# A change to a kernel

A Trainium2 kernel in raw Bass. Each change is traced through the code before it is run; then its result is given, and at the end why.

## The inputs

From the reference program:

~~~python
D_MODEL = 1024
BATCH = 1
SEQ = 256
DEPTH = 2
CHUNK = 64
Q_BLOCK = 128
P_DIM = 256
MLA_HEADS = 8
MLA_NOPE = 64
MLA_ROPE = 32
MLA_V = 64
Q_LORA = 256
KV_LORA = 256
ROPE_BASE = 10000.0
SB_HEADS = 8
SB_DIM = 64
FOX_HEADS = 16
FOX_DIM = 64
D_FF = ((-(-8 * D_MODEL // 3)) + 255) // 256 * 256
DEEPNORM_ALPHA = (2.0 * DEPTH) ** 0.25
DEEPNORM_BETA = (8.0 * DEPTH) ** -0.25
N_EVEN = (DEPTH + 1) // 2
N_ODD = DEPTH // 2
IN_A = Q_LORA + KV_LORA + MLA_ROPE
IN_B = 3 * SB_HEADS * SB_DIM
IN_C = 3 * FOX_HEADS * FOX_DIM + FOX_HEADS
MIX_A = MLA_HEADS * MLA_V + SB_HEADS * SB_DIM
MIX_C = FOX_HEADS * FOX_DIM
DEPTH_2 = 1
D_MIX = D_MODEL
RET_HEADS = 4
RET_DK = 128
RET_DV = 128
RET_CHUNK = 128
NSA_HEADS = 8
NSA_KV_GROUPS = 2
NSA_HPG = NSA_HEADS // NSA_KV_GROUPS
NSA_DH = 64
CMP_LEN = 32
CMP_STRIDE = 16
CMP_HID = 256
SEL_BLOCK = 64
SEL_TOPN = 16
WINDOW = 512
FORCED_SCORE = 1e9
ROPE_THETA = 10000.0
PEER_HEADS = 8
PEER_NKEYS = 128
PEER_TOPK = 16
PEER_DQ = 256
def setup_inputs(seed=0):
    out = dict(first_inputs(seed))
    for name, value in second_inputs(seed + 1).items():
        if name != "x":
            out[name + "_2"] = value
    return out
def setup_inputs(seed=0):
    import zlib
    import numpy as np
    out = dict(_drawn_inputs(seed))
    spreads = {}
    factors = {'a_q_norm': 8.0,
     'a_kv_norm': 8.0,
     'ple_b_gate': 8.0,
     'b_ada_2': 3.448,
     'g_norm_mix_2': 8.0,
     'pe_cmp_k_2': 8.0,
     'pe_cmp_v_2': 8.0,
     'w_cmp_k1_2': 3.569,
     'b_cmp_k1_2': 8.0,
     'w_cmp_k2_2': 3.546,
     'b_cmp_v1_2': 40.966,
     'g_norm_ffn_2': 7.647,
     'g_norm_final_2': 7.789}
    for name, (base, spread) in spreads.items():
        noise = np.random.default_rng([zlib.crc32(name.encode()), seed]).standard_normal(out[name].shape)
        drawn = base * np.exp(spread * noise) if base else spread * noise
        out[name] = __import__('jax').numpy.asarray(drawn.astype(out[name].dtype))
    for name, factor in factors.items():
        out[name] = (out[name] * factor).astype(out[name].dtype)
    return out
~~~

## The kernel

This version passes the check below. Parts that the changes do not touch are left out, as marked.

~~~python
from contextlib import ExitStack
import numpy as np
import concourse.bass as bass
from concourse import mybir
F32 = mybir.dt.float32
F32R = mybir.dt.float32r
U32 = mybir.dt.uint32
ALU = mybir.AluOpType
ACT = mybir.ActivationFunctionType
AX = mybir.AxisListType
ENG = mybir.EngineType
P = 128
S = 256
NT = S // P
D = 1024
KD = D // P
HALF = 512
# ... lines 18 to 20 left out
NH = 8
DH = 64
# ... lines 23 to 32 left out
FIRST = 36
TB = 4
# ... lines 35 to 43 left out
EARLY = {}
# ... lines 45 to 64 left out
    def did(self, instruction):
        instruction.then_inc(self.sem, 1)
        self.n += 1
        return (self.sem, self.n)
    def wait(self, *results):
        for r in results:
            if r is None:
                continue
            sem, value = r
            if self.seen.get(id(sem), 0) < value:
                self.e.wait_ge(sem, value)
                self.seen[id(sem)] = value
def build(nc, a, out):
# ... lines 78 to 80 left out
    T, C, V, G = pe.e, act.e, dve.e, pool.e
# ... lines 82 to 88 left out
    def sb(stack, name, shape, dt=F32):
        return stack.enter_context(nc.sbuf_tensor(name, shape, dt))
    def load(engine, dst, src, name):
        sem = nc.alloc_semaphore(f"ld_{name}")
        engine.dma_start(dst, src).then_inc(sem, 16)
        return (sem, 16)
    banks = base.enter_context(nc.psum_tensor("bank", [P, 8 * HALF], F32))
    bank = [banks[:, i * HALF:(i + 1) * HALF] for i in range(8)]
    keep = sb(base, "keep", [P, KEEP["_size"]])
    vec = sb(base, "vec", [P, VEC["_size"]])
    x = sb(base, "x", [P, NT, D])
    xs = sb(base, "xs", [P, KD, 2, S], F32R)
    xh, xl = xs[:, :, 0, :], xs[:, :, 1, :]
# ... lines 102 to 107 left out
    ident = keep[:, slice(*KEEP["ident"])]
    iota = keep[:, slice(*KEEP["iota"])]
    ones = keep[:, slice(*KEEP["ones"])]
# ... lines 111 to 119 left out
        src = stream[bass.ds(q, 1)].rearrange("a p n -> (a p) n")
# ... lines 121 to 131 left out
    def split_low(q, i=None, low=V):
# ... lines 133 to 135 left out
        low.tensor_tensor(wl[q % AHEAD][:, :], ring[slot][:, :], wh[q % AHEAD][:, :],
                          ALU.subtract).then_inc(s_low, 1)
# ... lines 138 to 163 left out
        n = len(held_pieces())
        held["from"] = None
        for _ in range(n):
            ada_step()
    def mm3(o, left, right, start, stop):
# ... lines 169 to 186 stand in the diff
                    first_token["done"] = pe.did(last)
            return last
        return step(products, hold=hold, meantime=meantime)
    def no_need(k):
        pass
    def project(left, nk, dst, width=HALF, need=no_need, hold=False, by_token=False):
        if width == HALF:
            for j in range(nk // 2):
                done = two_k(dst, j, nk, left, need_x if left[0] is xh else need, hold and 2 * j + 2 == nk,
                             by_token and 2 * j + 2 == nk)
            return done
        def products(h, l):
            for k in range(nk):
                for t in range(NT):
                    ts = slice(t * P, (t + 1) * P)
                    last = mm3(dst[t], (left[0][:, k, ts], left[1][:, k, ts]),
# ... lines 203 to 205 left out
    def feature_piece(dst, low=V):
        def products(h, l):
            for k in range(KD):
                need_x(k)
                last = mm3(dst, (h[:, k * P:(k + 1) * P], l[:, k * P:(k + 1) * P]),
                           (xh[:, k, :], xl[:, k, :]), k == 0, k == KD - 1)
# ... lines 212 to 218 left out
    def ada_now():
# ... lines 220 to 225 left out
        if n >= 1:
# ... lines 227 to 229 left out
            ada["done"].append(dve.did(V.tensor_tensor_reduce(
                out=t[:, :], in0=t[:, :], in1=ada["silu_c"][:, :], scale=1.0, scalar=0.0,
# ... lines 232 to 236 left out
    def turn_halves(src, dst_banks, first, second):
        out = []
        for t, normed in ((0, first), (1, second)):
            for k in range(KD):
                pe.wait(normed[k // 4])
                last = T.transpose(dst_banks[k // 2][:, (k % 2) * S + t * P:(k % 2) * S + (t + 1) * P],
                                   src[:, t, k * P:(k + 1) * P], ident)
                if t == 1 and k % 2:
                    out.append(pe.did(last))
        return out
    def split_banks(banks, turned, gain, bias, tmp, lows):
# ... lines 248 to 254 stand in the diff
                act.wait(g)
                g = act.did(C.activation(tmp[:, k + 1, :], banks[j][:, S:2 * S], ACT.Identity, bias=bias(k + 1),
                                         scale=gain(k + 1)))
                act.wait(g)
                src = tmp[:, k:k + 2, :]
                highs.append((act.did(C.activation(xh[:, 2 * j:2 * j + 2, :], src, ACT.Copy)), src))
# ... lines 261 to 269 stand in the diff
                    if q + 1 < pos["q"]:
                        split_high(q + 1 + AHEAD)
        held_over()
    def rsqrt(dst, src, eps_added):
        pool.wait(eps_added)
        return pool.did(G.tensor_tensor(dst, src, nhalf[:, 0:src.shape[1]], ALU.pow))
# ... lines 276 to 279 left out
    def residual_half(z, st, g, t, y, src):
        V.wait_ge(*y)
        gs = slice(g * HALF, (g + 1) * HALF)
        m = dve.did(V.scalar_tensor_tensor(z[:, t, gs], x[:, t, gs], ALPHA, src[:, :], ALU.mult, ALU.add))
        V.wait_ge(*m)
        return dve.did(V.bn_stats(st[:, t, g, :], z[:, t, gs]))
    def token_scale(st, t, stats_done):
# ... lines 287 to 291 left out
        return pool.did(G.tensor_tensor(ln_rstd[:, t:t + 1], ln_var[:, t:t + 1], nhalf[:, 0:1], ALU.pow))
    def layer_norm(z, st, first, y, src, turn_banks, g, b, lows, meanwhile=None):
        r0 = token_scale(st, 0, residual_half(z, st, 1, 0, first, src[0]))
        split_high(held["from"] + AHEAD)
        if meanwhile:
            meanwhile()
        s1 = residual_half(z, st, 1, 1, y, src[1])
# ... lines 299 to 305 stand in the diff
        for gs in (slice(0, HALF), slice(HALF, D)):
            n1.append(dve.did(V.tensor_scalar(z[:, 1, gs], z[:, 1, gs], ln_mv[:, 1, 0:1], ln_rstd[:, 1:2],
                                              ALU.subtract, ALU.mult)))
# ... lines 309 to 315 stand in the diff
        sv0, src = rms["sv0"], ss[:, :, 0]
        V.wait_ge(*squared)
        if n > 1:
            m = dve.did(V.tensor_reduce(sv0[:, :], ss[:, :, 0:n], AX.X, ALU.add))
            V.wait_ge(*m)
            src = sv0[:, :]
        rms["first"] = dve.did(V.tensor_scalar(sv0[:, :], src, 1.0 / D, 1e-6, ALU.mult, ALU.add))
        rms["powers"] = {}
    def rms_token(ss, n, t, squared):
        V.wait_ge(*rms["first"])
        V.wait_ge(*squared)
        e = dve.did(V.scalar_tensor_tensor(rms["sv"][:, t:t + 1], ss[:, t, n:n + 1], 1.0 / D, rms["sv0"][:, t:t + 1],
                                           ALU.mult, ALU.add))
        G.wait_ge(*e)
        rms["powers"][t] = pool.did(G.tensor_tensor(rms["rr"][:, t:t + 1], rms["sv"][:, t:t + 1], nhalf[:, 0:1], ALU.pow))
    def x_block(t, g, r):
        gs = slice(g * HALF, (g + 1) * HALF)
        m = dve.did(V.tensor_tensor(x[:, t, gs], z[:, t, gs], rows[:, r, gs], ALU.mult))
        V.wait_ge(*m)
        return dve.did(V.tensor_tensor(x[:, t, gs], x[:, t, gs], rows[:, r + 1, gs], ALU.add))
    def rope(dst, src, cos, sin, h, d, scope_tiles, ready, free=None):
# ... lines 337 to 343 left out
        dve.wait(*ready, free)
# ... lines 345 to 348 left out
        return pool.did(G.tensor_tensor(dst, tav, tbv, ALU.add)), m
# ... lines 350 to 356 left out
    def apart(v, ts, lo=0, n=None):
        return v[:, ts, lo * P:(v.shape[2] if n is None else (lo + n) * P)].rearrange("p t (h d) -> p t h d", d=P)[:, :, :, 0:DH]
    def zero_between(v):
        return pool.did(G.memset(v[:, :, :].rearrange("p t (h d) -> p (t h) d", d=P)[:, :, DH:P], 0.0))
    def value_pair(v, s, h):
        c0 = h * P - (h % 2) * DH
        return v[:, s, c0:c0 + P]
    def values_T(o, w, v, first=True, last=True):
        T.matmul(o, v[0], w[:, 0:S], start=first, stop=False, skip_group_check=True)
# ... lines 366 to 371 stand in the diff
        hi = act.did(C.activation(xh[:, 2 * j:2 * j + 2, :], src, ACT.Copy))
        dve.wait(hi)
        operand["ready"][j] = dve.did(V.tensor_tensor(xl[:, 2 * j:2 * j + 2, :], src, xh[:, 2 * j:2 * j + 2, :],
                                                      ALU.subtract))
    def softmax_stream(units, mask, scale, scores, turns, outs, taken, give, masked, fill, opened=None, closing=None,
# ... lines 377 to 385 left out
        expd, normed, turned, moved, valued = {}, {}, {}, {}, {}
# ... lines 387 to 400 left out
        for st in range(len(units) + 3):
            u = st
            if u < len(units):
                _, q, k, v, gate, _, _, ready = units[u]
                b = scores[u % 2]
                pe.wait(masked.get(u - 2), *ready())
# ... lines 407 to 410 left out
                masked[u] = dve.did(V.scalar_tensor_tensor(sc[u % 2][:, :], b[:, 0:384], scale, mask,
# ... lines 412 to 415 left out
                act.wait(mx, turned.get(u - 3))
                C.activation(pr[u % 3][:, 0:P], sc[u % 2][:, 0:P], ACT.Exp, bias=nm[:, u, 0:1],
                             accum_out=sums[:, u, 0:1])
                expd[u] = act.did(C.activation(pr[u % 3][:, P:384], sc[u % 2][:, P:384], ACT.Exp,
                                               bias=nm[:, u, 1:2], accum_out=sums[:, u, 1:2]))
# ... lines 421 to 423 left out
            if 0 <= u < len(units):
# ... lines 425 to 428 left out
                turned[u] = pe.did(last)
                lane = dve if u % 2 else act
                lane.wait(turned[u], valued.get(u - 2))
# ... lines 432 to 440 left out
            if 0 <= u < len(units):
                h, _, _, v, _, first, last_of_head, _ = units[u]
                b = outs[h // 4 % len(outs)]
                T.wait_ge(*moved[u])
                if h % 4 == 0 and first:
# ... lines 446 to 448 left out
                valued[u] = pe.did(values_T(head_region(b, h), pt[u % 2], v, h % 2 == 0 and first and not opened,
# ... lines 450 to 454 left out
    def pair_turn(dst, src, ready, banks, scale=1.0, lane=None):
        done = {}
        for j in range(len(src) // 2):
            b = banks[j % len(banks)]
            pe.wait(*ready, done.get(j - len(banks)))
            for kk in range(2):
                for t in range(NT):
                    s = src[2 * j + kk](t)
                    last = T.transpose(b[0:s.shape[1], kk * S + t * P:kk * S + (t + 1) * P], s, ident)
# ... lines 464 to 466 left out
            if lane is dve:
                V.wait_ge(*tr)
                done[j] = dve.did(V.tensor_copy(dst[0:rows, 2 * j:2 * j + 2, :], src_))
            else:
                C.wait_ge(*tr)
                done[j] = act.did(C.activation(dst[0:rows, 2 * j:2 * j + 2, :], src_, ACT.Copy, scale=scale))
# ... lines 473 to 475 left out
    def cst(nm_, lo=0, n=None):
        b0, e0 = EARLY[nm_]
        return con[:, b0 + lo:(e0 if n is None else b0 + lo + n)]
    layers = ExitStack()
    rows = sb(layers, "rows", [P, 5, D])
    ada["tile"] = [sb(layers, f"ada{i}", [P, D]) for i in range(2)]
    ada["sem"] = [nc.alloc_semaphore(f"ada_landed{i}") for i in range(2)]
    ada["silu_c"] = sb(layers, "silu_c", [P, D])
    ada["done"] = []
    xt_f = sb(layers, "x_feature_major", [P, KD, S])
    z = sb(layers, "z", [P, NT, D])
    ln_mv = sb(layers, "ln_mv", [P, NT, 2])
    ln_var = sb(layers, "ln_var", [P, NT])
    ln_rstd = sb(layers, "ln_rstd", [P, NT])
    ln_nbias = sb(layers, "ln_nbias", [P, 1])
# ... lines 491 to 510 left out
    for j in range(KD // 2):
        js = slice(2 * j, 2 * j + 2)
        act.wait(ld_xt[j])
        hi = act.did(C.activation(xh[:, js, :], xt_f[:, js, :], ACT.Copy))
        dve.wait(hi)
        operand["ready"].append(dve.did(V.tensor_tensor(xl[:, js, :], xt_f[:, js, :], xh[:, js, :], ALU.subtract)))
# ... lines 517 to 520 left out
    def load_behind(used, dst, src, nm_):
        G.wait_ge(s_used, used)
        return load(G, dst, src, nm_)
    def load_tables(used, first, after):
        lo, hi = EARLY[first][0], EARLY[after][0] if after else EARLY["_size"]
        return load_behind(used, con[:, lo:hi], a["early"][:, lo:hi], f"tables_{first}")
    ld_rope = load_tables(1, "cos_a", "chunked")
    later = {}
    def mixer_a():
# ... lines 530 to 542 left out
        cn = sb(scope, "c_n", [P, NT, HALF])
# ... lines 544 to 551 left out
        rt = [sb(scope, f"rope_a{i}", [P, HALF]) for i in range(2)]
# ... lines 553 to 556 left out
        pool.wait(operand["ready"][KD // 2 - 1])
# ... lines 558 to 603 left out
        turned = []
# ... lines 605 to 611 left out
        for k in range(4):
            dve.wait(turned[k // 2])
# ... lines 614 to 616 left out
        hi = act.did(C.activation(ch[:, :, :], cT, ACT.Copy))
        V.wait_ge(*hi)
# ... lines 619 to 713 left out
        def sb_values(h):
            T.wait_ge(*weighed[h])
            if h % 4 == 0:
                pe.wait(operand["ready"][2 + h // 4 - 1] if h else sv_in)
# ... lines 718 to 740 left out
    def mixer_c(st, norm):
# ... lines 742 to 759 left out
        def give(j, b, done):
            src = b[:, :].rearrange("p (a t) -> p a t", a=2)
            C.wait_ge(*done)
            hi = act.did(C.activation(mh[:, 2 * j:2 * j + 2, :], src, ACT.Copy))
            V.wait_ge(*hi)
# ... lines 765 to 782 left out
        def head_piece(kind, m, b):
            dst = qT if kind == "q" else kT
# ... lines 785 to 875 left out
    def ffn(st, scope, layer):
# ... lines 877 to 883 left out
        def wide(g, k, h, l):
            ks = slice(k * P, (k + 1) * P)
            T.matmul(g[:, :], h[:, ks], xs[:, k, :, :].rearrange("p a t -> p (a t)"), start=k == 0, stop=False,
                     skip_group_check=True)
            return T.matmul(g[:, 0:S], l[:, ks], xh[:, k, :], start=False, stop=k == KD - 1, skip_group_check=True)
# ... lines 889 to 897 left out
        def tile(u, i):
# ... lines 899 to 904 left out
            for piece, g in ((0, ga), (1, gb)):
# ... lines 906 to 916 left out
                elif piece == 0:
# ... lines 918 to 942 left out
            V.tensor_tensor(lrow, hf[u % 3][:, :], hrow, ALU.subtract).then_inc(s_gate, 1)
# ... lines 944 to 948 left out
        for u in range(9):
# ... lines 950 to 956 left out
            elif u == 4:
# ... lines 958 to 960 left out
                p_ready = dve.did(V.tensor_tensor(pll[:, :, :], pf[:, :, :], phh[:, :, :], ALU.subtract))
# ... lines 962 to 978 left out
        y = project((hh, hl), KF, sums[0:2], need=gated_in)
        for t in range(NT):
            residual_half(z, st, 0, t, y, sums[t])
        y = project((hh, hl), KF, sums[2:4], need=gated_in, hold=True, by_token=True)
# ... lines 983 to 989 left out
    def ple(scope, layer, p_in, product0, ss):
        u = sb(scope, f"ple_u{layer}", [P, NT, D])
        sig, done, ready = {}, {}, []
        def gate_sum(g, t, y):
            gs = slice(g * HALF, (g + 1) * HALF)
            V.wait_ge(*y)
            b = dve.did(V.tensor_tensor(u[:, t, gs], GATES[g][t][:, :], rows[:, 4, gs], ALU.add))
            C.wait_ge(*b)
            sig[t, g] = act.did(C.activation(u[:, t, gs], u[:, t, gs], ACT.Sigmoid))
        def gated(g, t, y, between=None):
            gs = slice(g * HALF, (g + 1) * HALF)
            V.wait_ge(*sig[t, g])
            V.wait_ge(*y)
            m = dve.did(V.tensor_tensor(u[:, t, gs], u[:, t, gs], PROJS[g][t][:, :], ALU.mult))
# ... lines 1004 to 1006 left out
            done[t, g] = dve.did(V.tensor_tensor(x[:, t, gs], x[:, t, gs], u[:, t, gs], ALU.add))
        def square(g, t):
            gs = slice(g * HALF, (g + 1) * HALF)
            C.wait_ge(*done[t, g])
            return act.did(C.activation(z[:, t, gs], x[:, t, gs], ACT.Square, accum_out=ss[:, t, g:g + 1]))
        def turn_half(g):
            out = []
            for t in range(NT):
                T.wait_ge(*done[max(t, 1 - g), g])
                for k in range(4):
                    last = T.transpose(LAST[2 * g + k // 2][:, (k % 2) * S + t * P:(k % 2) * S + (t + 1) * P],
                                       x[:, t, (4 * g + k) * P:(4 * g + k + 1) * P], ident)
                    if t == 1 and k % 2:
                        out.append(pe.did(last))
            return out
        def split_half(g, turned):
            his = []
            for j in range(2):
                src = LAST[2 * g + j][:, :].rearrange("p (a t) -> p a t", a=2)
                js = slice(4 * g + 2 * j, 4 * g + 2 * j + 2)
                C.wait_ge(*turned[j])
                his.append(act.did(C.activation(xh[:, js, :], src, ACT.Copy)))
            for j in range(2):
                src = LAST[2 * g + j][:, :].rearrange("p (a t) -> p a t", a=2)
                js = slice(4 * g + 2 * j, 4 * g + 2 * j + 2)
                V.wait_ge(*his[j])
                ready.append(dve.did(V.tensor_tensor(xl[:, js, :], src, xh[:, js, :], ALU.subtract)))
# ... lines 1034 to 1040 left out
        for j in range(3):
            two_k(GATES[0], j, KD, (xh, xl), need_x, meantime=lambda y, j=j: x_block(j % 2, j // 2, 2))
        two_k(GATES[0], 3, KD, (xh, xl), need_x, meantime=first_sums)
        two_k(GATES[1], 0, KD, (xh, xl), need_x, meantime=first_gated)
        two_k(GATES[1], 1, KD, (xh, xl), need_x)
# ... lines 1046 to 1048 left out
        two_k(GATES[1], 2, KD, (xh, xl), need_x)
# ... lines 1050 to 1053 left out
        y = two_k(GATES[1], 3, KD, (xh, xl), need_x, hold=True, by_token=True)
# ... lines 1055 to 1058 left out
        gate_sum(1, 1, y)
        if layer == 0:
            split_high(held["from"] + AHEAD)
            gated(1, 0, first_token["done"])
            gated(1, 1, y1)
# ... lines 1064 to 1069 stand in the diff
        else:
            rms_begin(ss, 1, s_)
            gated(1, 0, first_token["done"])
            s0 = square(1, 0)
            gated(1, 1, y1, lambda: rms_token(ss, 1, 0, s0))
# ... lines 1075 to 1082 left out
    def load_rows(lo, hi, read):
        G.wait_ge(*read)
        return load(G, rows[:, lo:hi, :], a["rows1"][lo:hi].unsqueeze(0).broadcast_to([P, hi - lo, D]), f"rows1_{lo}")
    ada["next"] = None
    for layer in range(2):
# ... lines 1088 to 1090 left out
        def norm1(first, y, src, layer=layer, st=st):
# ... lines 1092 to 1095 left out
            layer_norm(z, st, first, y, src, bank[4:8], f"ln1_g{layer}", f"ln1_b{layer}", (3,) if layer == 0 else (-1, 3))
        if layer == 1:
            mixer_c(st, norm1)
        else:
# ... lines 1100 to 1102 left out
            y = project((xh, xl), KD, bank[0:2])
            for t in range(NT):
                residual_half(z, st, 0, t, y, bank[t])
            y = project((xh, xl), KD, bank[2:4], hold=True, by_token=True)
# ... lines 1107 to 1111 left out
        first, y, sums, p_in = ffn(st, scope, layer)
# ... lines 1113 to 1117 left out
        layer_norm(z, st, first, y, sums[2:4], sums, f"ln2_g{layer}", f"ln2_b{layer}", (0, 1), meanwhile)
        ada["of"] = (0, 1)
        ss = sb(scope, f"rms_ss{layer}", [P, NT, 4])
        ple(scope, layer, p_in, product["ple"], ss)
        if layer == 0:
            release()
            scope.close()
# ... lines 1125 to 1131 stand in the diff
        for gs in (slice(0, HALF), slice(HALF, D)):
# ... lines 1133 to 1139 stand in the diff
        split_banks(banks, turned, lambda k: gains[:, which * KD + k:which * KD + k + 1],
                    lambda k: mod[:, shift + k:shift + k + 1], tmp, (0, 1) if which == 0 else (3,))
    def diagonals(dg, col):
        for k in range(KD):
            d_ = dve.did(V.tensor_scalar(dg[:, k, :], ident, mod[:, col + k:col + k + 1], None, ALU.mult))
        return d_
    def row_of(row, dg, ready):
        T.wait_ge(*ready)
# ... lines 1148 to 1152 left out
        for g in range(2):
            c = act.did(C.activation(row[:, g * HALF:(g + 1) * HALF], bank[6 + g][:, :], ACT.Copy))
# ... lines 1155 to 1160 left out
    ga1_row = sb(scope, "ga1", [P, D])
    row_diag = sb(scope, "row_diag", [P, KD, P])
    ss2 = sb(scope, "rms_ss2", [P, NT, 4])
    inner = ExitStack()
    QC = 256
    rtab = [sb(inner, f"rope_n{i}", [P, HALF]) for i in range(2)]
    rot = [sb(inner, f"rotated{i}", [P, NT, QC]) for i in range(4)]
    rv = sb(inner, "rv", [P, NT, HALF])
    rg = sb(inner, "rg", [P, NT, HALF])
    rmix = sb(inner, "ret_mix", [P, NT, HALF])
    kdup = {n: sb(inner, f"kdup_{n}", [P, NT, 2, 2, DH]) for n in ("kc", "vc", "ks", "kw")}
# ... lines 1172 to 1177 left out
    nqT = sb(inner, "nqT", [P, NH // 2, S])
    kTz = {n: sb(inner, f"kT_{n}", [P, 2, 2, S]) for n in ("ks", "kw")}
# ... lines 1180 to 1210 left out
    for n in ("ks", "kw"):
        kz_zero = pool.did(G.memset(kTz[n][:, :, :, :], 0.0))
    V.memset(nh8[:, :], -0.5)
    for n in ("kc", "vc"):
        V.memset(shifted[n][DH:P, :, S - 1:S], 0.0)
    read, added, turned_in = {}, {}, {}
# ... lines 1217 to 1226 stand in the diff
                           k == 0 and (t == 0 or two_banks), k == KD - 1)
                if by_token and t == 0 and kk == 3:
                    first_token["done"] = pe.did(last)
            return last
        return step(products, hold=by_token, meantime=meantime)
    def both(b):
        quarter(b, (xh, xl), 0, need_x)
        return quarter(b, (xh, xl), 4, need_x)
    def by_token(b):
        return b[:, :].rearrange("p (t c) -> p t c", t=NT)
    def rope_quarter(n, b, h, d, kind, y):
        hd = d // 2
        src = by_token(b)[:, :, 0:h * d].rearrange("p t (h d) -> p t h d", h=h)
# ... lines 1240 to 1243 left out
        dve.wait(added.get("last"))
        V.tensor_tensor(ta, src, cos.broadcast_to([P, NT, h, d]), ALU.mult)
        V.tensor_tensor(tb[:, :, :, 0:hd], src[:, :, :, hd:d], sin[:, :, :, 0:hd].broadcast_to([P, NT, h, hd]), ALU.mult)
        read[n] = dve.did(V.tensor_tensor(tb[:, :, :, hd:d], src[:, :, :, 0:hd],
                                          sin[:, :, :, hd:d].broadcast_to([P, NT, h, hd]), ALU.mult))
        G.wait_ge(*read[n])
        return ta, tb
    def rotated_quarter(n, b, h, d, kind, y, r, free=None):
        rope_quarter(n, b, h, d, kind, y)
        pool.wait(free)
        added[n] = added["last"] = pool.did(G.tensor_tensor(rot[r][:, :, :].rearrange("p t c -> p (t c)"), rtab[0][:, :],
                                                            rtab[1][:, :], ALU.add))
    def turn_quarter(n, r, b, dst, free):
        pe.wait(added[n], free)
        for kk in range(2):
            for t in range(NT):
                last = T.transpose(b[:, kk * S + t * P:kk * S + (t + 1) * P], rot[r][:, t, kk * P:(kk + 1) * P], ident)
        tr = pe.did(last)
        C.wait_ge(*tr)
        turned_in[n] = act.did(C.activation(dst, b[:, :].rearrange("p (a t) -> p a t", a=2), ACT.Copy))
    def turn_key(n, b, ready, free):
        pe.wait(ready, free)
# ... lines 1266 to 1271 left out
        turned_in[n] = act.did(C.activation(kT[n][:, :, :], b[:, :].rearrange("p (a t) -> p a t", a=2), ACT.Copy))
    def turn_shifted(n, b, ready, free):
        pe.wait(ready, free)
# ... lines 1275 to 1281 left out
        turned_in[n] = act.did(C.activation(shifted[n][DH:P, :, 0:S - 1],
                                            b[DH:P, :].rearrange("p (a t) -> p a t", a=2)[:, :, 1:S], ACT.Copy))
    def turn_key_apart(n, b, ready, free):
        pe.wait(ready, free)
        for g in range(2):
            for t in range(NT):
                last = T.transpose(b[:, g * S + t * P:g * S + (t + 1) * P],
                                   kdup[n][:, t, g, :, :].rearrange("p a d -> p (a d)"), ident)
        tr = pe.did(last)
        C.wait_ge(*tr)
        act.wait(kz_zero)
        even = act.did(C.activation(kTz[n][0:DH, 0, :, :], b[0:DH, :].rearrange("p (a t) -> p a t", a=2), ACT.Copy))
        V.wait_ge(*even)
        dve.wait(kz_zero)
        turned_in[n] = dve.did(V.tensor_copy(kTz[n][DH:P, 1, :, :], b[DH:P, :].rearrange("p (a t) -> p a t", a=2)))
    def doubled(n, ta, tb, i):
# ... lines 1298 to 1301 left out
        added[n] = added["last"] = k_
    def windows_sum(n, pe_name, free=None):
        V.wait_ge(*turned_in[n])
        dve.wait(free)
        for g in range(2):
            sv_ = shifted[n][:, g, :].rearrange("p (c w) -> p w c", w=16)
            for half in range(2):
                added["sum", n] = dve.did(V.tensor_tensor(
                    win[:, 8 * half:8 * half + 8, g, :], sv_[:, 0:16:2, half:half + NCB],
                    vcol(pe_name, 8 * half, 8).unsqueeze(2).broadcast_to([P, 8, NCB]), ALU.add))
    def windows_high(n):
        C.wait_ge(*added["sum", n])
        added["high", n] = act.did(C.activation(whole[n][:, :, :, :], win[:, :, :, :], ACT.Copy))
    def windows_low(n):
# ... lines 1316 to 1332 stand in the diff
        vdup = act.did(C.activation(kdup["vc"][:, t, :, :, :],
# ... lines 1334 to 1340 stand in the diff
    act.wait(read["kw"])
    vw_in = act.did(C.activation(nvw[:, :, :, DH:P], by_token(bank[4])[:, :, P:QC].rearrange("p t (g d) -> p t g d", g=2), ACT.Copy))
    turn_shifted("vc", bank[2], vdup, read["kcs"])
    f = feature_piece(bank[5][:, 0:S])
    C.wait_ge(*f)
    sg_ = act.did(C.activation(gt_f[:, :], bank[5][0:3 * NH, 0:S], ACT.Sigmoid))
    windows_sum("vc", "pe_v")
    windows_high("vc")
# ... lines 1349 to 1358 stand in the diff
    td = pe.did(last)
    C.wait_ge(*td)
    for t in range(NT):
        gd = act.did(C.activation(gt[:, t, :].rearrange("p (b h) -> p b h", b=3),
                                  bank[5][:, S + t * 32:S + t * 32 + 3 * NH].rearrange("p (h b) -> p b h", b=3), ACT.Copy))
# ... lines 1364 to 1366 left out
    def give(j, b, done):
        src = b[:, :].rearrange("p (a t) -> p a t", a=2)
        C.wait_ge(*done)
        hi = act.did(C.activation(mh[:, 2 * j:2 * j + 2, :], src, ACT.Copy))
        V.wait_ge(*hi)
        split_mix[j] = dve.did(V.tensor_tensor(ml[:, 2 * j:2 * j + 2, :], src, mh[:, 2 * j:2 * j + 2, :], ALU.subtract))
        return split_mix[j]
    def cmp_piece(n, i, b):
        if i == 0:
            pe.wait(added["win", n])
        def products(h, l):
            for kk in range(4):
                k = 4 * i + kk
                cs = slice(kk * CMPH, (kk + 1) * CMPH)
# ... lines 1381 to 1388 left out
    def cmp_hidden(n, bias, b):
# ... lines 1390 to 1395 left out
        for m in range(2):
            src = b[:, S + m * 32:S + m * 32 + 2 * NCB].rearrange("p (g c) -> p g c", g=2)
            if n == "kc":
                last = act.did(C.activation(hid[:, m, :, :], src, ACT.Gelu_apprx_tanh, bias=vcol(bias, m)))
            else:
                for g in range(2):
                    last = act.did(C.activation(hidv[:, m, g, :, 0:NCB], src[:, g, :].unsqueeze(1).broadcast_to([P, 4, NCB]),
                                                ACT.Gelu_apprx_tanh, bias=vcol(bias, m)))
# ... lines 1404 to 1417 left out
    def cmp_keys(b):
# ... lines 1419 to 1424 left out
        for odd in range(2):
            r_ = slice(odd * DH, (odd + 1) * DH)
            cmp_in["k"] = act.did(C.activation(kc_pair[r_, :, odd, :], b[r_, 384:384 + 2 * NCB].rearrange("p (g c) -> p g c", g=2),
                                               ACT.Copy))
    def cmp_scores(b):
        pe.wait(cmp_in["k"])
        for t in range(NT):
            for m in range(NH // 2):
                last = T.matmul(b[:, t * S + m * 2 * NCB:t * S + (m + 1) * 2 * NCB], nqT[:, m, t * P:(t + 1) * P],
# ... lines 1434 to 1445 left out
        for t in range(NT):
            d_ = dve.did(V.tensor_tensor(sc_[:, t, :, :], sc_[:, t, :, :], cmx[:, t, :].unsqueeze(2).broadcast_to([P, NH, NCB]),
                                         ALU.subtract))
# ... lines 1449 to 1468 left out
    def cmp_turn(b):
# ... lines 1470 to 1476 left out
        cmp_in["turned"] = act.did(C.activation(pcT[:, :, :], b[:, :].rearrange("p (a t) -> p a t", a=2), ACT.Copy))
# ... lines 1478 to 1481 left out
    def closing(g):
        pe.wait(cmp_in["turned"], cmp_in["v"])
# ... lines 1484 to 1487 left out
    def ret_scores(h, b, free):
        pe.wait(turned_in["rq0"], turned_in["rq1"], turned_in["rk0"], turned_in["rk1"] if h >= 2 else None, free)
# ... lines 1490 to 1518 left out
    def ret_norm(c):
        V.wait_ge(*copied["rstd"])
        for h in (2 * c, 2 * c + 1):
            for t in range(NT):
                c0 = t * QC + h % 2 * P
                copied["norm", c] = dve.did(V.tensor_scalar(
                    rmix[:, t, h * RDK:(h + 1) * RDK], bank[5 + c][:, c0:c0 + P], rmv[:, t, h, 0:1],
                    rrs[:, t * RH + h:t * RH + h + 1], ALU.subtract, ALU.mult))
    def ret_gate(c):
        gs = slice(c * QC, (c + 1) * QC)
        V.wait_ge(*copied[f"rg{c}"])
        V.wait_ge(*copied["norm", c])
        copied["gated", c] = dve.did(V.tensor_tensor(rmix[:, :, gs], rmix[:, :, gs], rg[:, :, gs], ALU.mult))
    def ret_turn(c):
        b = bank[5 + c]
        T.wait_ge(*copied["gated", c])
        for kk in range(2):
            for t in range(NT):
                last = T.transpose(b[:, kk * S + t * P:kk * S + (t + 1) * P], rmix[:, t, c * QC + kk * P:c * QC + (kk + 1) * P],
                                   ident)
        give(c, b, pe.did(last))
    def copied_out(n, dst, c, kind, b, y):
        C.wait_ge(*y)
        copied[n] = act.did(C.activation(dst[:, :, c * QC:(c + 1) * QC], by_token(b), kind))
# ... lines 1543 to 1547 left out
    def fill(st):
        if st == 0:
            quarter(bank[7], (xh, xl), 0, need_x)
            turn_quarter("rq0", 2, bank[6], rqT[:, 0:2, :], read["rq0"])
# ... lines 1552 to 1565 left out
        elif st == 3:
            pe.wait(turned_in["rq0"])
# ... lines 1568 to 1575 left out
        elif st == 5:
            pe.wait(turned_in["rq1"])
# ... lines 1578 to 1590 left out
        elif st == 8:
            pe.wait(turned_in["rk0"])
# ... lines 1593 to 1648 left out
    pe.wait(turned_in["nq0"], turned_in["nq1"], vs_in, vw_in, read["kw"], turned_in["vc"], turned_in["kc"])
# ... lines 1650 to 1657 left out
    def residual_quarter(g, y):
        gs = slice(g * QC, (g + 1) * QC)
# ... lines 1660 to 1664 left out
    def square_quarter(g, t, ready):
        gs = slice(g * QC, (g + 1) * QC)
        C.wait_ge(*ready)
# ... lines 1668 to 1681 left out
    gs = slice(3 * QC, D)
# ... lines 1683 to 1703 left out
    WA = sb(peer, "weighted", [P, NE, S])
# ... lines 1705 to 1729 left out
    def down(q, s, u, n, first=False):
# ... lines 1731 to 1804 left out
    turned_in = act.did(C.activation(bank[7], V16.rearrange("p t n k -> p (t n k)"), ACT.Copy))
# ... lines 1806 to 1818 left out
    dve.wait(turned_in)
    at = 0
    for lo, n_a, n_b in ((0, 1, 16), (1, 3, 8), (4, 4, 4), (8, 8, 1)):
# ... lines 1822 to 1886 left out
    def turn_route(n_, src, ready, dst):
        pe.wait(ready)
# ... lines 1889 to 1929 left out
    def route_copy(g):
        lo = FIRST + g + 1
        C.wait_ge(s_wp, g + 1)
        C.activation(WA[:, lo:NE, TB * g:TB * g + TB], by_tile(g)[:, lo:NE, :], ACT.Copy).then_inc(s_wc, 1)
    def route_multiply(g):
        hi = FIRST + g + 1
        dst = WA[:, 0:hi, TB * g:TB * g + TB]
        V.wait_ge(s_wc, g + 1)
        V.wait_ge(s_gelu, hi)
        V.tensor_tensor(dst, dst, by_tile(g)[:, 0:hi, :], ALU.mult).then_inc(s_wm, 1)
# ... lines 1940 to 1992 left out
    def weigh(q, s, u, n, first=False):
# ... lines 1994 to 2000 left out
    def parts(u, n, used, s):
# ... lines 2002 to 2005 left out
        V.tensor_tensor(wal[u % 3][:, :], tile_row(u, n), wah[u % 3][:, :], ALU.subtract).then_inc(s_parts, 1)
    summed_up = {}
    def up(q, s, u, n):
        T.wait_ge(s_parts, n * 2 + (2 * u + 2))
        plain = isinstance(n, int)
        def products(h, l):
            for t in range(NT):
                ts = slice(t * P, (t + 1) * P)
                for g in range(2):
                    gs = slice(g * HALF, (g + 1) * HALF)
# ... lines 2016 to 2026 left out
        weigh(q, s, u, n, first=i is None and u < 3)
# ... lines 2028 to 2075 left out
    sv, rr = WA[:, 9, 0:2 * NT].rearrange("p (t g) -> p t g", t=NT), WA[:, 10, 0:NT]
# ... lines 2077 to 2079 left out
    def last_sum(t, g):
        gs = slice(g * HALF, (g + 1) * HALF)
# ... lines 2082 to 2095 left out
    def last_out(t, g, r):
        gs = slice(g * HALF, (g + 1) * HALF)
# ... lines 2098 to 2100 left out
        sp.dma_start(out[t * P:(t + 1) * P, gs], y[:, t, gs]).then_inc(s_out, 16)
# ... lines 2102 to 2116 left out
def constants():
# ... lines 2118 to 2123 left out
    def rope_table(d):
# ... lines 2125 to 2128 left out
        both = lambda v: v.reshape(NT, P, d).transpose(1, 0, 2).reshape(P, NT * d)
# ... lines 2130 to 2231 left out
~~~

## The check

Each version is built for the chip and then run in the instruction-level simulator with its race detector on. The run must end, and the outputs must be finite and agree with the reference within bounds. A version can fail by a data race, a semaphore race, a deadlock, NaN or inf, wrong values, a read of memory that it has not written, or a refusal by the build. The simulator fills memory that was never written with NaN and refuses most reads of bytes that still belong to an earlier tile.

## Change 1, to the kernel above

~~~diff
--- before.py
+++ after.py
@@ -169,18 +169,19 @@
         T.matmul(o, left[0], right[0], start=start, stop=False, skip_group_check=True)
         T.matmul(o, left[0], right[1], start=False, stop=False, skip_group_check=True)
         return T.matmul(o, left[1], right[0], start=False, stop=stop, skip_group_check=True)
-    operand = {"ready": []}
+    operand = {"ready": [], "first": None}
     def need_x(k):
-        if operand["ready"]:
+        if k == 0 and operand["first"]:
+            pe.wait(operand["first"])
+        elif operand["ready"]:
             pe.wait(operand["ready"][k // 2])
     first_token = {}
     def two_k(dst, j, nk, left, need, hold=False, by_token=False, meantime=None):
         def products(h, l):
             ks = (2 * j, 2 * j + 1)
-            for k in ks:
-                need(k)
             for a_, b_ in ((0, 0), (0, 1), (1, 0), (1, 1)):
                 t, kk = (a_, b_) if by_token else (b_, a_)
+                need(ks[kk])
                 k, ts, cs = ks[kk], slice(t * P, (t + 1) * P), slice(kk * HALF, (kk + 1) * HALF)
                 last = mm3(dst[t], (left[0][:, k, ts], left[1][:, k, ts]), (h[:, cs], l[:, cs]), k == 0, k == nk - 1)
                 if by_token and t == 0 and kk == 1:
@@ -248,7 +249,18 @@
         operand["ready"] = []
         highs = []
         for j in range(len(banks) + 1):
-            if j < len(banks):
+            if j == 0:
+                dve.wait(turned[0])
+                g = dve.did(V.tensor_scalar(tmp[:, 0, :], banks[0][:, 0:S], gain(0), bias(0), ALU.mult, ALU.add))
+                C.wait_ge(*g)
+                g1 = act.did(C.activation(tmp[:, 1, :], banks[0][:, S:2 * S], ACT.Identity, bias=bias(1), scale=gain(1)))
+                V.wait_ge(*g)
+                h = dve.did(V.tensor_copy(xh[:, 0, :], tmp[:, 0, :]))
+                V.wait_ge(*h)
+                operand["first"] = dve.did(V.tensor_tensor(xl[:, 0, :], tmp[:, 0, :], xh[:, 0, :], ALU.subtract))
+                C.wait_ge(*g1)
+                highs.append((act.did(C.activation(xh[:, 1, :], tmp[:, 1, :], ACT.Copy)), None))
+            elif j < len(banks):
                 k = 2 * j
                 dve.wait(turned[j])
                 g = dve.did(V.tensor_scalar(tmp[:, k, :], banks[j][:, 0:S], gain(k), bias(k), ALU.mult, ALU.add))
@@ -261,9 +273,12 @@
             if j > 0:
                 i = j - 1
                 hi, src = highs[i]
-                dve.wait(hi)
-                operand["ready"].append(dve.did(V.tensor_tensor(xl[:, 2 * i:2 * i + 2, :], src, xh[:, 2 * i:2 * i + 2, :],
-                                                                ALU.subtract)))
+                V.wait_ge(*hi)
+                if i == 0:
+                    lo = dve.did(V.tensor_tensor(xl[:, 1, :], tmp[:, 1, :], xh[:, 1, :], ALU.subtract))
+                else:
+                    lo = dve.did(V.tensor_tensor(xl[:, 2 * i:2 * i + 2, :], src, xh[:, 2 * i:2 * i + 2, :], ALU.subtract))
+                operand["ready"].append(lo)
                 if i in lows:
                     q = held["from"] + lows.index(i)
                     split_low(q + AHEAD)
@@ -299,7 +314,10 @@
         V.wait_ge(*r0)
         nb = dve.did(V.scalar_tensor_tensor(ln_nbias[:, :], ln_mv[:, 0, 0:1], -1.0, ln_rstd[:, 0:1], ALU.mult, ALU.mult))
         C.wait_ge(*nb)
-        n0 = act.did(C.activation(z[:, 0, :], z[:, 0, :], ACT.Identity, bias=ln_nbias[:, 0:1], scale=ln_rstd[:, 0:1]))
+        n0 = []
+        for gs in (slice(0, HALF), slice(HALF, D)):
+            n0.append(act.did(C.activation(z[:, 0, gs], z[:, 0, gs], ACT.Identity, bias=ln_nbias[:, 0:1],
+                                           scale=ln_rstd[:, 0:1])))
         r1 = token_scale(st, 1, s1)
         V.wait_ge(*r1)
         n1 = []
@@ -309,7 +327,7 @@
         if -1 in lows:
             split_low(held["from"] + AHEAD)
             split_high(held["from"] + 1 + AHEAD)
-        turned = turn_halves(z, turn_banks, (n0, n0), n1)
+        turned = turn_halves(z, turn_banks, n0, n1)
         split_banks(turn_banks, turned, lambda k: vcol(g, k), lambda k: vcol(b, k), xt_f, lows)
     rms = {"sv0": sb(base, "rms_sv0", [P, NT]), "sv": sb(base, "rms_sv", [P, NT]), "rr": sb(base, "rms_rr", [P, NT])}
     def rms_begin(ss, n, squared):
@@ -366,6 +384,7 @@
         return T.matmul(o[:, P:S], v[1], w[:, S:384], start=False, stop=last, skip_group_check=True)
     def new_operand():
         operand["ready"] = [None] * (KD // 2)
+        operand["first"] = None
     def deliver(j, b, done):
         src = b[:, :].rearrange("p (a t) -> p a t", a=2)
         act.wait(done)
@@ -1064,6 +1083,7 @@
             split_high(held["from"] + 1 + AHEAD)
             split_half(1, turn_half(1))
             operand["ready"] = ready
+            operand["first"] = None
             for q in held_pieces():
                 split_low(q + AHEAD)
             held_over()
@@ -1125,7 +1145,9 @@
     def rms_operand(which, src, banks, dst, tmp):
         rr, r = rms["rr"], rms["powers"]
         C.wait_ge(*r[0])
-        n0 = act.did(C.activation(dst[:, 0, :], src[:, 0, :], ACT.Copy, scale=rr[:, 0:1]))
+        n0 = []
+        for gs in (slice(0, HALF), slice(HALF, D)):
+            n0.append(act.did(C.activation(dst[:, 0, gs], src[:, 0, gs], ACT.Copy, scale=rr[:, 0:1])))
         split_high(held["from"] + AHEAD)
         V.wait_ge(*r[1])
         n1 = []
@@ -1133,7 +1155,7 @@
             n1.append(dve.did(V.tensor_scalar(dst[:, 1, gs], src[:, 1, gs], rr[:, 1:2], None, ALU.mult)))
         if which:
             keep_running(banks[0], 20)
-        turned = turn_halves(dst, banks, (n0, n0), n1)
+        turned = turn_halves(dst, banks, n0, n1)
         if not which:
             keep_running(bank[6], 16)
         shift = 3 * KD if which else 0
@@ -1217,10 +1239,9 @@
     def quarter(b, left, k0, need, by_token=False, meantime=None):
         two_banks = isinstance(b, tuple)
         def products(h, l):
-            for k in range(k0, k0 + 4):
-                need(k)
             for n_ in range(8):
                 t, kk = (n_ // 4, n_ % 4) if by_token else (n_ % 2, n_ // 2)
+                need(k0 + kk)
                 k, ts, cs = k0 + kk, slice(t * P, (t + 1) * P), slice(kk * QC, (kk + 1) * QC)
                 dst = b[t][:, 0:QC] if two_banks else b[:, t * QC:(t + 1) * QC]
                 last = mm3(dst, (left[0][:, k, ts], left[1][:, k, ts]), (h[:, cs], l[:, cs]),
@@ -1316,17 +1337,17 @@
         V.wait_ge(*added["high", n])
         added["win", n] = dve.did(V.tensor_tensor(whole_l[n][:, :, :, :], win[:, :, :, :], whole[n][:, :, :, :],
                                                   ALU.subtract))
+    y = both(bank[1])
+    dg1 = diagonals(row_diag, 2 * KD)
+    rotated_quarter("nq0", bank[1], 4, DH, "n", y, 0)
     y = both(bank[0])
-    dg1 = diagonals(row_diag, 2 * KD)
-    rotated_quarter("nq0", bank[0], 4, DH, "n", y, 0)
-    y = both(bank[1])
     ga1, ga1_done = row_of(ga1_row, row_diag, dg1)
-    rotated_quarter("nq1", bank[1], 4, DH, "n", y, 1)
+    rotated_quarter("nq1", bank[0], 4, DH, "n", y, 1)
     y = both(bank[2])
     pair_ab = rope_quarter("kcs", bank[2], 4, DH, "n", y)
     doubled("kc", *pair_ab, 0)
     doubled("ks", *pair_ab, 1)
-    turn_quarter("nq0", 0, bank[0], nqT[:, 0:2, :], read["nq0"])
+    turn_quarter("nq0", 0, bank[1], nqT[:, 0:2, :], read["nq0"])
     y = both(bank[3])
     C.wait_ge(*y)
     for t in range(NT):
@@ -1334,7 +1355,7 @@
                                     bank[3][:, t * QC:t * QC + P].rearrange("p (g d) -> p g d", g=2).unsqueeze(2)
                                     .broadcast_to([P, 2, 2, DH]), ACT.Copy))
     vs_in = act.did(C.activation(nvs[:, :, :, DH:P], by_token(bank[3])[:, :, P:QC].rearrange("p t (g d) -> p t g d", g=2), ACT.Copy))
-    turn_quarter("nq1", 1, bank[1], nqT[:, 2:4, :], read["nq1"])
+    turn_quarter("nq1", 1, bank[0], nqT[:, 2:4, :], read["nq1"])
     y = both(bank[4])
     pair_ab = rope_quarter("kw", bank[4], 2, DH, "n", y)
     doubled("kw", *pair_ab, 0)
@@ -1349,10 +1370,10 @@
     turn_shifted("kc", bank[3], added["kc"], vs_in)
     pe.wait(ga1_done)
     quarter(bank[6], (xh, xl), 0, need_x, meantime=lambda y: windows_low("vc"))
-    turn_key_apart("ks", bank[0], added["ks"], turned_in["nq0"])
+    turn_key_apart("ks", bank[0], added["ks"], turned_in["nq1"])
     y = quarter(bank[6], (xh, xl), 4, need_x)
     rotated_quarter("rq0", bank[6], 2, RDK, "r", y, 2)
-    turn_key_apart("kw", bank[1], added["kw"], turned_in["nq1"])
+    turn_key_apart("kw", bank[1], added["kw"], turned_in["nq0"])
     pe.wait(sg_)
     for t in range(NT):
         last = T.transpose(bank[5][:, S + t * 32:S + t * 32 + 3 * NH], gt_f[:, t * P:(t + 1) * P], ident[0:3 * NH, 0:3 * NH])
~~~

### Trace

**Step 1: the hunks in order.**
1. `operand` gains `"first"`. `need_x(0)` waits on it when it is set. `two_k` calls `need(ks[kk])` before each product instead of both needs up front.
2. `split_banks`, j == 0: feature block 0 is split on VectorE alone, and block 1's high part moves to ScalarE. This touches `banks[0]`, `tmp[:, 0:2]`, `xh[:, 0:2]` and `xl[:, 0, :]`.
3. `split_banks`, tail: at i == 0 only `xl[:, 1, :]` is written, and `ready[0]` is that result.
4. `layer_norm`: `n0` becomes two ACTIVATEs over halves of `z[:, 0, :]`, and `turn_halves` receives the list.
5. `new_operand` clears `first`.
6. `ple` of layer 0 clears `first`.
7. `rms_operand`: `n0` in halves, as in hunk 4.
8. `quarter`: `need(k0 + kk)` per product.
9. Banks 0 and 1 swap roles for `nq0` and `nq1`, as do the turns and the `free` results passed for them.

**Step 2: block 0 in `split_banks`.** VectorE runs `dve.wait(turned[0])`, then reads `banks[0][:, 0:S]` into `tmp[:, 0, :]` as result g. ScalarE runs `C.wait_ge(*g)`, then reads `banks[0][:, S:2*S]`. Do two engines read one bank at once? The Trainium skill's PSUM page says that even read against read on one bank and quadrant raises a collision. VectorE's next instructions are `tensor_copy(xh[:, 0, :], tmp[:, 0, :])` and the subtract, both in SBUF. Its next PSUM read is j = 1, from `banks[1]`. The ScalarE read of bank 0 begins only after g completes, so there is no collision inside the helper.

**Step 3: same-engine dependencies there.** The skill's VectorE page warns that the drain does not make a same-engine read after write safe. The copy reads g's output behind `V.wait_ge(*g)`. The subtract reads the copy's output behind `V.wait_ge(*h)`. ScalarE reads `tmp[:, 1, :]` behind `C.wait_ge(*g1)`. Each read has its own wait.

**Step 4: j = 1, 2 and 4.** At j = 1, i = 0 and `highs[0]` is (result, None). The None is not used, because the `if i == 0` arm names `tmp[:, 1, :]` directly. `V.wait_ge(*hi)` covers `xh[:, 1, :]`, and `xl[:, 1, :]` becomes `ready[0]`. At j = 2, i = 1 uses the pair slice `xl[:, 2:4, :]`. At j = 4 the first branches are skipped and i = 3 yields `ready[3]`. The list keeps four entries in order, so `lows` indices and `ready[KD // 2 - 1]` keep their meaning. VectorE results share one rising counter, so `ready[0]` also implies `first`.

**Step 5: old contents of `xh[:, 0, :]`.** VectorE is now the writer. Earlier PE reads of `xh` precede the transposes on PE, and `turned[0]` is counted on the last transpose of its pair. Matmuls complete in program order, so `dve.wait(turned[0])` covers them. An fp32 SBUF input written to the F32R `xh` has the output type that VectorE already writes in `xl`. Rounding differences cancel, since `xl` subtracts whatever `xh` holds.

**Step 6: can ScalarE and VectorE block each other?** ScalarE waits g, then its own g1, then j = 1's g. VectorE waits `turned[0]`, g, h, `turned[1]`, then `hi` of block 1. `hi` depends only on g and g1, both issued earlier. No cycle.

**Step 7: stale `first`.** Could `need_x(0)` wait on an older operand's result? Each `split_banks` assigns it at j = 0. `deliver`'s operand is reset by `new_operand`, and `ple` of layer 0 resets it beside `operand["ready"] = ready`. At the start it is None and the printed load loop fills `ready`. The printed operand replacements all clear it or set it.

**Step 8: needs inside the loops.** `two_k` with j = 0, not by token: (t, kk) runs (0,0), (1,0), (0,1), (1,1), with needs 0, 0, 1, 1. By token it runs 0, 1, 0, 1. Block 1 is read only after `need(1)`, which waits `ready[0]`. `quarter` with k0 = 0 goes through n_ = 0 to 7 with kk = 0,0,1,1,2,2,3,3, each need before its `mm3`. `feature_piece` calls `need_x(k)` for each k. `pe.wait` drops repeats through `seen`. `gated_in` is left out and is now called twice per block. FFN's own need calls are left out too.

**Step 9: the half normalisations.** `turn_halves` waits `normed[k // 4]`: k = 0..3 read columns 0 to 511, behind `n0[0]`; k = 4..7 read 512 to 1023, behind `n0[1]`. The earlier start lets PE write `turn_banks` sooner. In the ffn case `src` is `sums[2:4]` and the banks are `sums`, so is `src[1]` still being read? `s1` is issued on VectorE before `nb`, and `C.wait_ge(*nb)` precedes both halves, so that read has finished. In `rms_operand` both halves follow `C.wait_ge(*r[0])`, and `n0[0]` is permitted no earlier than the old `n0` could begin. Which banks `ple` is still reading then is decided by the list passed in, which is not printed.

**Step 10: the first PE write after `first`.** This is the serious question. Previously, leaving the first need implied that `banks[0]` was fully evacuated. Now `first` does not cover ScalarE's g1 read of `banks[0][:, S:2*S]`. If the first product's output lies in `banks[0]`, PE writes a bank that ScalarE may be reading. If it lies in a later bank of the list, untransferred transposes are overwritten.

For the second block, the first output is now `bank[1]`, through `both(bank[1])`. `bank[0]` comes second, after k = 7 has waited `ready[3]`, so its evacuation is closed. That order fits a list holding bank 0 but not bank 1, yet the `rms_operand` call with its banks is left out.

For `ple`, the first output is `GATES[0]`, while the transposes are in `sums`. The old `two_k` there waited only `ready[0]` before writing both banks of `GATES[0]`, so neither could hold `sums[1]` to `sums[3]`; only `sums[0]` stays open. FFN's `ga` after the turn in `bank[4:8]` and PEER's first output are left out.

**Step 11: the bank swap.** `nq0` is produced in bank 1, read by `rotated_quarter("nq0", bank[1], ...)`, and turned into bank 1 behind `read["nq0"]`. `nq1` follows the same path in bank 0 behind `read["nq1"]`. `turn_key_apart("ks", bank[0], ...)` needs bank 0's last reader, `turned_in["nq1"]`, and receives it. `kw` on bank 1 receives `turned_in["nq0"]`. The `rot` indices 0 and 1 and the halves of `nqT` are unchanged. `turned_in["ks"]` and `["kw"]` still mark banks 0 and 1 for later users.

**Step 12: weighing.** No printed line yields a failure. The riskiest new access is PE's first product after `first`, beside ScalarE's read of `banks[0]`. For the NSA block, `y = both(bank[1])` before `y = both(bank[0])` keeps PE off bank 0 until `ready[3]`. The remaining exposure is in bank lists not printed, and would show as a PSUM race. The forecast is a pass, with a race as the runner-up.

Verdict before the run: it passes the check (chance of passing: 70 in 100).

### Result

The version passed the check. It also gave the right result on a Trainium2 chip.

## Why change 1 passed

A near version failed with a data race:

~~~text
PsumBankConflict: PSUM bank conflict (core 0): PE WRITE(bank) and the earlier Activation READ(bank) both use PSUM bank 0, partitions 0-31, and nothing orders them: the earlier instruction is Activation instruction #629 and engine PE is only synchronized with Activation instructions through #627.
Prior Instruction I-6969 : ACT Activation wait:S[dve_done]>=407 out=[dt.float32@x_feature_major_set+256:[[2048, 128], [1, 256]]] in=[dt.float32@bank_set+256:[[4096, 128], [1, 256]], dt.float32@mod_set+1:[[48, 128], [1, 1]], dt.float32@gains_set+1:[[16, 128], [1, 1]], 0] func=ActivationFunctionType.Identity  update:S[act_done]++1
[cut]
~~~

From that version to this one:

~~~diff
--- before.py
+++ after.py
@@ -1338,15 +1338,15 @@
         added["win", n] = dve.did(V.tensor_tensor(whole_l[n][:, :, :, :], win[:, :, :, :], whole[n][:, :, :, :],
                                                   ALU.subtract))
+    y = both(bank[1])
+    dg1 = diagonals(row_diag, 2 * KD)
+    rotated_quarter("nq0", bank[1], 4, DH, "n", y, 0)
     y = both(bank[0])
-    dg1 = diagonals(row_diag, 2 * KD)
-    rotated_quarter("nq0", bank[0], 4, DH, "n", y, 0)
-    y = both(bank[1])
     ga1, ga1_done = row_of(ga1_row, row_diag, dg1)
-    rotated_quarter("nq1", bank[1], 4, DH, "n", y, 1)
+    rotated_quarter("nq1", bank[0], 4, DH, "n", y, 1)
     y = both(bank[2])
     pair_ab = rope_quarter("kcs", bank[2], 4, DH, "n", y)
     doubled("kc", *pair_ab, 0)
     doubled("ks", *pair_ab, 1)
-    turn_quarter("nq0", 0, bank[0], nqT[:, 0:2, :], read["nq0"])
+    turn_quarter("nq0", 0, bank[1], nqT[:, 0:2, :], read["nq0"])
     y = both(bank[3])
     C.wait_ge(*y)
@@ -1356,5 +1356,5 @@
                                     .broadcast_to([P, 2, 2, DH]), ACT.Copy))
     vs_in = act.did(C.activation(nvs[:, :, :, DH:P], by_token(bank[3])[:, :, P:QC].rearrange("p t (g d) -> p t g d", g=2), ACT.Copy))
-    turn_quarter("nq1", 1, bank[1], nqT[:, 2:4, :], read["nq1"])
+    turn_quarter("nq1", 1, bank[0], nqT[:, 2:4, :], read["nq1"])
     y = both(bank[4])
     pair_ab = rope_quarter("kw", bank[4], 2, DH, "n", y)
@@ -1371,8 +1371,8 @@
     pe.wait(ga1_done)
     quarter(bank[6], (xh, xl), 0, need_x, meantime=lambda y: windows_low("vc"))
-    turn_key_apart("ks", bank[0], added["ks"], turned_in["nq0"])
+    turn_key_apart("ks", bank[0], added["ks"], turned_in["nq1"])
     y = quarter(bank[6], (xh, xl), 4, need_x)
     rotated_quarter("rq0", bank[6], 2, RDK, "r", y, 2)
-    turn_key_apart("kw", bank[1], added["kw"], turned_in["nq1"])
+    turn_key_apart("kw", bank[1], added["kw"], turned_in["nq0"])
     pe.wait(sg_)
     for t in range(NT):
~~~

The change lets PE start block 0's product early: `need_x(0)` now waits only on `operand["first"]`, VectorE's subtract for `xl[:, 0, :]`. That wait does not cover ScalarE's `g1`, which reads `banks[0][:, S:2*S]` into `tmp[:, 1, :]`.

The near version's first consumer was `y = both(bank[0])`. The message names that pair: an earlier Activation READ of bank 0 (Identity, input `bank_set+256`, output `x_feature_major_set+256`) and a PE WRITE of bank 0. The Activation is #629, and PE was synchronised only through #627. The offset 256 = S and the bias `mod_set+1` identify block 1's `g1`; the PE write is a k = 0 product of `both(bank[0])`, since from k = 1 on PE has waited `ready[0]`, which covers `g1`.

Here `y = both(bank[1])` comes first. Its loop runs kk = 0 to 3 twice, so `need(k0 + kk)` waits `ready[0]` at k = 1 and `ready[3]` by k = 7. `ready[0]` is issued after `V.wait_ge(*hi)`, and `hi` follows `C.wait_ge(*g1)`. When PE reaches `y = both(bank[0])`, `g1` is ordered before it.

The rule comes from the message and the skill's PSUM page: two engines may not use one bank and quadrant at once, different columns included.

The trace in hindsight. The forecast was right. Step 10 decided it: `first` leaves `g1` unordered, and the swap to `both(bank[1])` makes PE wait `ready[3]` before bank 0. One detail of step 1 is false: block 1's high part does not move to ScalarE, because the old `C.activation(xh[:, 2 * j:2 * j + 2, :], src, ACT.Copy)` already wrote it there; what moves is block 0's high part, from ScalarE to VectorE. The outcome does not depend on it.

Step 9's "so that read has finished" rests on issue order, which holds because the wait on `nb` counts every earlier `dve.did`; `V.wait_ge(*m)` in `residual_half` closes it as well. Step 10's claim about `GATES[0]` is an inference from the earlier kernel, with part of `ple` left out. The lists passed to `rms_operand`, FFN's banks, PEER's first output and `gated_in` were also left out. The pass settles those for the simulator, and the message shows bank 0 was `banks[0]` for that operand.

To carry over. When a wait for a whole operand is split so that a consumer starts on its first block, check whether the old wait also covered another engine's read of the PSUM bank the consumer's output goes to, and which bank is written first.
